# A change to a kernel

A Trainium2 kernel in Tile for eight cores. Each change is traced through the code before it is run; then its result is given, and at the end why.

## The inputs

From the reference program:

~~~python
D_MODEL = 1024
BATCH = 1
SEQ = 2048
DEPTH = 1
MIX_WIDTH = D_MODEL
ATT_WIDTH = MIX_WIDTH // 2
RWKV_WIDTH = MIX_WIDTH - ATT_WIDTH
HD_ATT = 64
H_ATT = ATT_WIDTH // HD_ATT
HD_RWKV = 64
H_RWKV = RWKV_WIDTH // HD_RWKV
Q_LORA = 256
KV_LATENT = 128
IDX_HEADS = 8
IDX_DIM = 64
TOPK_MAX = 256
Q_BLOCK = 128
NUM_BUCKETS = 32
MAX_DISTANCE = 128
DECAY_LORA = 64
AAA_LORA = 64
GATE_LORA = 160
GN_EPS = 64e-5
ATT_COLS = Q_LORA + KV_LATENT + IDX_DIM + IDX_HEADS
RWKV_COLS = 3 * RWKV_WIDTH + DECAY_LORA + AAA_LORA + GATE_LORA
IN_COLS = ATT_COLS + RWKV_COLS
D_FF = -(-8 * D_MODEL // 768) * 256
NORM_EPS = 1e-6
kernel_name = "hybrid_dsa_rwkv7_sandwich_adaln"
~~~

## The kernel

This version passes the check below. Parts that the changes do not touch are left out, as marked.

~~~python
import contextlib
import ml_dtypes
import numpy as np
import concourse.bass as bass
import concourse.tile as tile
from concourse import mybir
from concourse.kernels.custom_comms.mesh import tile_mesh_allgather_device, tile_mesh_alltoall_device
F32 = mybir.dt.float32
BF = mybir.dt.bfloat16
FH = mybir.dt.float16
FR = mybir.dt.float32r
AF = mybir.ActivationFunctionType
OP = mybir.AluOpType
AX = mybir.AxisListType
GROUPS = [list(range(8))]
ALL8 = ("core_a", "core_b", "hbm")
NBIS = 13
DFF = 2816
NFT = DFF // 128
def input_shard_spec():
    return {"ada_w": (None, None, ALL8), "ada_b": (None, ALL8)}
def _t5_bucket(rel):
    nf = np.maximum(rel, 1).astype(np.float32)
    large = 16 + (np.log(nf / np.float32(16)) / np.float32(np.log(8.0)) * np.float32(16)).astype(np.int32)
    return np.where(rel < 16, rel, np.minimum(large, 31))
def _consts():
# ... lines 27 to 37 left out
    D = np.zeros((128, 8, 128))
# ... lines 39 to 42 left out
    E = np.zeros((128, 16))
    E[p, p % 16] = 1
    cols["E"] = E
    F = np.zeros((128, 8))
# ... lines 47 to 52 left out
    for par in range(2):
# ... lines 54 to 62 left out
class Arena:
    def __init__(self, pool, base, size):
        self.pool, self.cur, self.end, self.tags = pool, base, base + size, {}
    def __call__(self, shape, dt, name, tag=None, bufs=1, size=0):
        tag = tag or name
        if tag not in self.tags:
            n = mybir.dt.size(dt)
            for d in shape[1:]:
                n *= d
            n = max(size, (n + 31) // 32 * 32)
            self.tags[tag] = self.cur, bufs
            self.cur += n * bufs
            assert self.cur <= self.end, (name, self.cur, self.end)
        off, bufs = self.tags[tag]
        return self.pool.tile(shape, dt, name=name, tag=tag, bufs=bufs, offset=off)
def kernel(tc, ins, outs):
    with contextlib.ExitStack() as es:
        _kernel(tc, ins, outs, es)
def _kernel(tc, ins, outs, es):
    nc = tc.nc
    pid = nc.partition_id()
    V, S, G, PE = nc.vector, nc.scalar, nc.gpsimd, nc.tensor
    dma = nc.sync.dma_start
    def mm(out, lhsT, rhs, start, stop):
        PE.matmul(out, lhsT, rhs, start=start, stop=stop, skip_group_check=True)
    carr, coff = _consts()
    cdram = nc.inline_tensor(carr.astype(ml_dtypes.bfloat16), name="kconst_b")
# ... lines 90 to 104 left out
    ohdram = nc.inline_tensor(oh.astype(ml_dtypes.bfloat16), name="kconst_oh")
    big = es.enter_context(tc.sbuf_pool(name="big", bufs=1))
    pp = es.enter_context(tc.psum_pool(name="pp", bufs=1))
    KB = 1024
    cp = Arena(big, 0 * KB, 44 * KB)
    attw = Arena(big, 44 * KB, 28 * KB)
    qsE = Arena(big, 72 * KB, 12 * KB)
    qs = Arena(big, 84 * KB, 56 * KB)
    qsB = Arena(big, 178 * KB, 28 * KB)
    rkA = Arena(big, 72 * KB, 8 * KB)
    rkB = Arena(big, 80 * KB, 28 * KB)
    rkC = Arena(big, 92 * KB, 16 * KB)
    scA = Arena(big, 108 * KB, 32 * KB)
    early = Arena(big, 140 * KB, 38 * KB)
    ew = Arena(big, 178 * KB, 12 * KB)
    ixS = Arena(big, 116 * KB, 8 * KB)
    ixr = Arena(big, 124 * KB, 4 * KB)
    ck = Arena(big, 194 * KB, 12 * KB)
    cr = Arena(big, 140 * KB, 28 * KB)
    cs = Arena(big, 168 * KB, 30 * KB)
    wk2 = Arena(big, 128 * KB, 12 * KB)
    fwA = Arena(big, 140 * KB, 25 * KB)
    fwX = Arena(big, 108 * KB, 16 * KB)
    fwW = Arena(big, 165 * KB, 40 * KB)
    fwD = Arena(big, 72 * KB, 55 * KB)
    fwO = Arena(big, 165 * KB, 32 * KB)
    PSB = {"ps": (0, 4), "wide": (0, 2), "acc": (8192, 1), "tp": (10240, 1), "r": (12288, 2)}
    def ps(tag="ps", dt=F32):
        off, bufs = PSB[tag]
        n = (512 if dt == F32 else 1024) * (2 if tag == "wide" else 1)
        return pp.tile([128, n], dt, name="ps_" + tag, tag=tag, bufs=bufs, offset=off)
    pos = {}
    def load_rows(part, dst, names, q):
        n = 0
        for name in names:
            src = ins[name]
            if len(src.shape) == 3:
                src = src.rearrange("o h d -> o (h d)")
            ln = src.shape[1]
            full, rem = ln // 128, ln % 128
            if full:
                q.dma_start(out=dst[n:n + full, :], in_=src[:, 0:full * 128].rearrange("o (a p) -> (o a) p", p=128))
            if rem:
                q.dma_start(out=dst[n + full:n + full + 1, 0:rem], in_=src[:, full * 128:ln])
            pos[name] = (part, n)
            n += full + (1 if rem else 0)
        return n
    tabw = cp([1, 8], F32, "tabw")
    V.memset(tabw[:], 0.0)
    S.activation(tabw[:, 0:1], tabw[:, 1:2], AF.Exp)
    crow = cp([14, 128], BF, "crow")
    load_rows(0, crow, ["c", "ada_b"], nc.scalar)
    kb = cp([128, carr.shape[1]], BF, "kb")
    nc.scalar.dma_start(out=kb[:, 0:256], in_=cdram[:, 0:256])
    ada = qs([128, 8, 768], BF, "ada")
    adv = ins["ada_w"][0].rearrange("(k p) c -> p k c", p=128)
    for kt in range(0, 8, 2):
        dma(out=ada[:, kt:kt + 2, :], in_=adv[:, kt:kt + 2, :])
    vrow = [cp([128, 128], BF, f"vrow{i}") for i in range(2)]
    for i in range(2):
        G.memset(vrow[i][:], 0.0)
    load_rows(0, vrow[0], ["mix_pre_norm", "idx_k_norm", "kv_norm", "q_norm"], nc.sync)
    xc = qs([128, 2, 1024], BF, "xc")
    xi = cp([128, 2, 1024], BF, "xi")
    xcv = ins["x"].rearrange("o (r t p) d -> p (o r) t d", r=8, t=2)
    xiv = ins["x"].rearrange("o (t q r) d -> q t (o r) d", t=2, r=8)
    for t in range(2):
        dma(out=xc[:, t, :], in_=xcv[:, bass.ds(pid, 1), t, :].rearrange("q o d -> q (o d)"))
    for t in range(2):
        dma(out=xi[:, t, :], in_=xiv[:, t, bass.ds(pid, 1), :].rearrange("q o d -> q (o d)"))
    watt = qs([128, 8, 464], BF, "watt")
    win = ins["w_in"][0].rearrange("(k p) c -> p k c", p=128)
    for kt in range(0, 8, 4):
        dma(out=watt[:, kt:kt + 4, 8:464], in_=win[:, kt:kt + 4, 0:456])
    G.tensor_copy(watt[:, :, 0:8], watt[:, :, 456:464])
    kf = cp([128, c32.shape[1]], F32, "kf")
    dma(out=kf[:], in_=cdram32[:, :])
    rt = cp([128, 2], F32, "rt")
    dma(out=rt[:], in_=rdram[bass.ds(pid, 1), :, :].rearrange("o p c -> p (o c)"))
    xp = qs([1, 1024], BF, "xp")
    dma(out=xp[:], in_=ins["x"][0, bass.ds((pid * 256 + 2047) % 2048, 1), :])
    load_rows(1, vrow[1], ["w0", "a0", "k_k", "k_a", "r_k", "ln_x_gain", "ln_x_bias", "mu_shift", "ffn_pre_norm", "mix_post_norm", "ffn_post_norm"], nc.sync)
    wiq = qs([128, 2, 512], BF, "wiq")
    dma(out=wiq[:], in_=ins["w_idx_q"][0].rearrange("(k p) h d -> p k (h d)", p=128))
    wrk = early([128, 8, 1824], BF, "wrk")
    for kt in range(4):
        dma(out=wrk[:, kt, :], in_=win[:, kt, 456:2280])
    def K(name):
        a, n = coff[name]
        return kb[:, a:a + n]
    identb = K("ident")
    id32 = cp([128, 128], F32, "id32")
    V.tensor_copy(id32[:], identb)
    ident32 = id32[:]
    ident16 = cp([128, 128], FH, "ident16")
    V.tensor_copy(ident16[:], identb)
    smask = cp([128, 1024], BF, "smask")
    G.memset(smask[:], 1.0)
# ... lines 203 to 205 left out
    def rsqrt(out, in_):
        n = 1
        for d in in_.shape[1:]:
            n *= d
        G.tensor_tensor(out, in_, nhalf[:in_.shape[0], :n], op=OP.pow)
    def C(name, i=0, n=1):
        part, o = pos[name]
        return cv[:, 128 * part + o + i:128 * part + o + i + n]
    def row_stat(src, npart, ncol, inv_n, eps, out, tag):
        junk = cp([128, 1024], BF, "junk", bufs=1)
        S.activation(junk[:npart, :ncol], src, AF.Square, accum_out=out)
        V.tensor_scalar(out, out, inv_n, eps, op0=OP.mult, op1=OP.add)
        rsqrt(out, out)
    def rst(tag="rs", bufs=4):
        return cp([128, 1], F32, tag, bufs=bufs)
    def norm_x(xt, tag):
        rs = rst(tag, 1)
        row_stat(xt, 128, 1024, 1.0 / 1024, 1e-6, rs[:], tag)
        xn = qsB([128, 1024], F32, "xn" + tag)
        V.tensor_scalar(xn[:], xt, rs[:], None, op0=OP.mult)
        return xn
    pst = ps("ps", BF)
    PE.transpose(pst[:, :14], crow[:], identb[0:14, 0:14])
    ccol = cp([128, 14], F32, "ccol")
    V.tensor_copy(ccol[:], pst[:, :14])
# ... lines 231 to 233 left out
    V.scalar_tensor_tensor(sc32[:], th[:], 1.0, ccol[:, 0:8], op0=OP.add, op1=OP.mult)
    V.tensor_scalar(sc32[:], sc32[:], 0.5, None, op0=OP.mult)
    schl = cp([128, 8, 2], FH, "schl")
    V.tensor_copy(schl[:, :, 0], sc32[:])
    V.tensor_tensor(schl[:, :, 1], sc32[:], schl[:, :, 0], op=OP.subtract)
    psm = ps()
    for kt in range(8):
        for j in range(6):
            mm(psm[:, 2 * j:2 * j + 2], ada[:, kt, 128 * j:128 * j + 128], schl[:, kt, :], kt == 0 and j == 0, kt == 7)
    mod_my = cp([128, 6], F32, "mod_my")
    V.tensor_reduce(mod_my[:], psm[:, 0:12].rearrange("p (j t) -> p j t", t=2), axis=AX.X, op=OP.add)
    V.tensor_tensor(mod_my[:], mod_my[:], ccol[:, 8:14], op=OP.add)
    mod = cp([128, 8, 6], F32, "mod")
    tile_mesh_allgather_device(tc, mod[:], mod_my[:], "R p f -> S p R f", replica_groups=GROUPS)
    modv = mod[:].rearrange("p r j -> p (r j)")
    cv = cp([128, 256], F32, "cv")
    cvb = cp([128, 16], BF, "cvb")
    def load_cv(part):
        pst2 = ps("tp", BF)
        PE.transpose(pst2[:, :128], vrow[part][:], identb)
        V.tensor_copy(cv[:, 128 * part:128 * part + 128], pst2[:, :128])
        if part == 0:
            V.tensor_copy(cvb[:], pst2[:, :16])
    load_cv(0)
    xns = {}
# ... lines 259 to 267 left out
    def norm_T(nm, hi, lo, coloff):
        for q in range(4):
            p = ps()
            for k in range(2):
                for t in range(2):
                    PE.transpose(p[:, 256 * k + 128 * t:256 * k + 128 * t + 128], xns[nm, t][:, 128 * (2 * q + k):128 * (2 * q + k) + 128], ident32)
            for k in range(2):
                kt = 2 * q + k
                h32 = qs([128, 256], F32, "h32", bufs=4)
                if k == 0:
                    S.activation(h32[:], p[:, 256 * k:256 * k + 256], AF.Identity, bias=modv[:, kt:kt + 1], scale=s_m[:, kt:kt + 1])
                else:
                    V.tensor_scalar(h32[:], p[:, 256 * k:256 * k + 256], s_m[:, kt:kt + 1], modv[:, kt:kt + 1], op0=OP.mult, op1=OP.add)
                hs = hi[:, kt, coloff:coloff + 256]
                G.tensor_copy(hs, h32[:])
                V.tensor_tensor(lo[:, kt, :], h32[:], hs, op=OP.subtract)
    norm_T("c", hc_hi, hc_lo, 1)
    ikn = cp([128, 1], F32, "ikn")
# ... lines 286 to 290 left out
    for kt in range(8):
# ... lines 292 to 295 left out
    for t in range(2):
# ... lines 297 to 311 left out
        p3 = ps("tp", FH)
        PE.transpose(p3[:, 0:128], kv_my[:, 256 + 128 * t:384 + 128 * t], ident16[:])
        V.tensor_copy(kv_my[:, 128 * t:128 * t + 128], p3[:, 0:128])
    kvg = cp([128, 8, 768], FH, "kvg")
    tile_mesh_allgather_device(tc, kvg[:], kv_my[:], "R p f -> S p R f", replica_groups=GROUPS)
    G.dma_start(out=kb[:, 256:], in_=cdram[:, 256:])
    wuq = qsE([128, 2, 512], BF, "wuq")
    G.dma_start(out=wuq[:], in_=ins["w_uq"][0].rearrange("(k p) h d -> p k (h d)", p=128))
    wuk = qsE([128, 8, 64], BF, "wuk")
    G.dma_start(out=wuk[:], in_=ins["w_uk"][0].rearrange("h c d -> c h d"))
    rb = qsE([32, 8], BF, "rb")
    G.dma_start(out=rb[:], in_=ins["rel_bias"][:, :])
    ohw = qsE([32, 376], BF, "ohw")
    G.dma_start(out=ohw[:], in_=ohdram[:, bass.ds(7 - pid, 376)])
    wuv = attw([128, 8, 64], BF, "wuv")
    G.dma_start(out=wuv[:], in_=ins["w_uv"][0].rearrange("h c d -> c h d"))
    for kt in range(4, 8):
        G.dma_start(out=wrk[:, kt, :], in_=win[:, kt, 456:2280])
    wdu = early([128, 512], BF, "wdu")
    G.dma_start(out=wdu[0:64, :], in_=ins["w_decay_up"][0])
    G.dma_start(out=wdu[64:128, :], in_=ins["w_aaa_up"][0])
    wgu = early([128, 2, 512], BF, "wgu")
    G.dma_start(out=wgu[:, 0, :], in_=ins["w_gate_up"][0, 0:128, :])
    G.dma_start(out=wgu[0:32, 1, :], in_=ins["w_gate_up"][0, 128:160, :])
    norm_T("i", hi_hi, hi_lo, 0)
    xpr = rst("xpr", 1)
    row_stat(xp[:], 1, 1024, 1.0 / 1024, 1e-6, xpr[0:1], "xpr")
    xpn = qsB([1, 1024], FH, "xpn")
    V.tensor_scalar(xpn[:], xp[:], xpr[0:1], None, op0=OP.mult)
    pxp = ps("r")
    for k in range(8):
        mm(pxp[:, 2 * k:2 * k + 1], xpn[:, 128 * k:128 * k + 128], ident16[0:1, 0:1], True, True)
    hp = cp([128, 8], F32, "hp")
    V.tensor_tensor(hp[:], pxp[:, 0:16].rearrange("p (k t) -> p k t", t=2)[:, :, 0], s_m[:], op=OP.mult)
    V.tensor_tensor(hp[:], hp[:], modv[:, 0:8], op=OP.add)
    V.tensor_scalar(hc_hi[:, :, 0], hp[:], rt[:, 1:2], None, op0=OP.mult)
    cq_hi = qsE([128, 2, 256], FH, "cq_hi")
    cq_lo = qs([128, 2, 256], FH, "cq_lo")
    iqT = attw([128, 2, 8, 128], FH, "iqT")
    iqlo = attw([64, 2, 8, 128], FH, "iqlo")
    qaT = attw([128, 2, 8, 128], FH, "qaT")
    kvg8 = cp([128, 1], F32, "kvg8")
    V.tensor_scalar(kvg8[:], C("kv_norm"), 0.125, None, op0=OP.mult)
    aiw = cp([128, 2, 8], F32, "aiw")
    sgs, cqns, ps0 = [], [], []
    for t in range(2):
        p = ps()
        ps0.append(p)
        for kt in range(8):
            for lo in (0, 1):
                l = (hi_lo if lo else hi_hi)[:, kt, 128 * t:128 * t + 128]
                mm(p[:, 0:264], l, watt[:, kt, 0:264], lo == 0 and kt == 0, lo == 1 and kt == 7)
    for t in range(2):
        p = ps0[t]
        rq = rst()
        row_stat(p[:, 8:264], 128, 256, 1.0 / 256, 1e-6, rq[:], "rq")
        cqn = qs([128, 256], F32, "cqn", bufs=2)
        V.tensor_scalar(cqn[:], p[:, 8:264], rq[:], None, op0=OP.mult)
        cqns.append(cqn)
    for t in range(2):
        p5 = ps()
        for k in range(2):
            PE.transpose(p5[:, 128 * k:128 * k + 128], cqns[t][:, 128 * k:128 * k + 128], ident32)
        for k in range(2):
            cqT = qs([128, 128], F32, "cqT", bufs=4)
            V.tensor_scalar(cqT[:], p5[:, 128 * k:128 * k + 128], C("q_norm", k), None, op0=OP.mult)
            S.activation(cq_hi[:, k, 128 * t:128 * t + 128], p5[:, 128 * k:128 * k + 128], AF.Copy, scale=C("q_norm", k))
            V.tensor_tensor(cq_lo[:, k, 128 * t:128 * t + 128], cqT[:], cq_hi[:, k, 128 * t:128 * t + 128], op=OP.subtract)
        sg = cp([128, 8], F32, "sg", bufs=2)
        sgs.append(sg)
        V.tensor_scalar(sg[:], ps0[t][:, 0:8], 0.0, 2.0, op0=OP.is_ge, op1=OP.mult)
        V.tensor_scalar(sg[:], sg[:], -1.0, None, op0=OP.add)
        V.tensor_tensor(aiw[:, t, :], ps0[t][:, 0:8], sg[:], op=OP.mult)
    iq32s, iqhls, iqls = [], [], []
# ... lines 386 to 398 left out
        p7 = ps("ps", FH)
# ... lines 400 to 402 left out
        p8 = ps("ps", FH)
# ... lines 404 to 407 left out
    pw = ps("ps", BF)
# ... lines 409 to 430 left out
    def proj(i, m):
        p = ps("r")
        for kt in range(8):
            mm(p[:m, 0:257], wrk[:, kt, 128 * i:128 * i + m], hc_hi[:, kt, :], kt == 0, kt == 7)
        return p
    load_cv(1)
    omu = cp([128, 15], F32, "omu")
    V.tensor_scalar(omu[:], C("mu_shift", 0, 15), -1.0, 1.0, op0=OP.mult, op1=OP.add)
    def shifted(i, m, out):
        p = proj(i, m)
        s1 = ew([128, 257], F32, "s1", bufs=1)
        S.activation(s1[:m], p[:m, 0:257], AF.Copy, scale=C("mu_shift", i)[:m])
        V.scalar_tensor_tensor(out, p[:m, 1:257], omu[:m, i:i + 1], s1[:m, 0:256], op0=OP.mult, op1=OP.add)
# ... lines 444 to 456 left out
    tokV = rkA([128, 2, 4, 128], BF, "tokV")
    At, Kt, Btl, Kh, Bh = [ck(A4, BF, nm) for nm in ("At", "Kt", "Btl", "Kh", "Bh")]
    GC = cp([128, 4, 4], F32, "GC")
    hw0 = cp([128, 8], F32, "hw0")
    V.tensor_scalar(hw0[:, 0:4], C("w0", 0, 4), 0.5, None, op0=OP.mult)
    V.tensor_scalar(hw0[:, 4:8], C("a0", 0, 4), 0.5, None, op0=OP.mult)
    ka = cp([128, 8], F32, "ka")
    V.tensor_scalar(ka[:, 0:4], C("k_a", 0, 4), 0.5, None, op0=OP.mult)
    V.tensor_scalar(ka[:, 4:8], C("k_a", 0, 4), -0.5, 1.0, op0=OP.mult, op1=OP.add)
    CD = -0.5 * float(np.exp(-0.5))
    k_ = ew(A4, FH, "k_")
    kk = ew(A4, FH, "kk")
    kk2 = ew(A4, BF, "kk2", tag="kk2")
    tha = ew(A4, FH, "tha")
    ld = rkB(A4, F32, "ld")
    L = rkB(A4, F32, "L")
    lp = rkB(A4, F32, "lp")
    Gf = rkB(A4, BF, "Gf")
    Gi = rkB(A4, BF, "Gi")
    Gp = rkB(A4, BF, "Gp")
    r_ = rkB(A4, FH, "r_")
    t1 = rkB(A4, FH, "t1")
    k2 = rkB(A4, FH, "k2")
    bb = rkB(A4, FH, "bb")
    rkk = rkB(A4, BF, "rkk")
    pnt = ps("r")
    for a in range(4):
        shifted(4 + a, 128, k_[:, a, :])
        V.tensor_scalar(kk[:, a, :], k_[:, a, :], C("k_k", a), None, op0=OP.mult)
        S.activation(kk2[:, a, :], kk[:, a, :], AF.Square)
        for t in range(2):
            mm(pnt[:, 8 * t + 2 * a:8 * t + 2 * a + 2], kk2[:, a, 128 * t:128 * t + 128], K("hsel"), True, True)
    ninv = cp([128, 16], F32, "ninv")
    V.tensor_scalar(ninv[:], pnt[:, 0:16], 1e-24, None, op0=OP.max)
    rsqrt(ninv[:], ninv[:])
    nex = ew([128, 16, 64], FH, "nex", tag="kk2")
    G.tensor_copy(nex[:], ninv[:].unsqueeze(2).to_broadcast([128, 16, 64]))
    for a in range(4):
        pz = ps("r")
        mm(pz[:, 0:256], wdu[0:64, 128 * a:128 * a + 128], wa[0:64, :], True, True)
        S.activation(ld[:, a, :], pz[:, 0:256], AF.Tanh, scale=0.5, bias=hw0[:, a:a + 1])
        pa = ps("r")
        mm(pa[:, 0:256], wdu[64:128, 128 * a:128 * a + 128], wa[64:128, :], True, True)
        S.activation(tha[:, a, :], pa[:, 0:256], AF.Tanh, scale=0.5, bias=hw0[:, 4 + a:5 + a])
        V.tensor_scalar(t1[:, a, :], tha[:, a, :], ka[:, a:a + 1], ka[:, 4 + a:5 + a], op0=OP.mult, op1=OP.add)
    f2 = lambda T: T[:].rearrange("p a t -> p (a t)")
    V.tensor_scalar(f2(ld), f2(ld), CD, CD, op0=OP.mult, op1=OP.add)
    V.tensor_tensor_scan(f2(L), smask[:], f2(ld), 0.0, op0=OP.mult, op1=OP.add)
    S.activation(f2(Gf), f2(L), AF.Exp)
    S.activation(f2(Gi), f2(L), AF.Exp, scale=-1.0)
    G.tensor_tensor(f2(lp), f2(L), f2(ld), op=OP.subtract)
    S.activation(f2(Gp), f2(lp), AF.Exp)
    S.activation(GC[:], L[:].rearrange("p a (c t) -> p a c t", t=64)[:, :, :, 63], AF.Exp)
    V.tensor_tensor(f2(k2), f2(k_), f2(t1), op=OP.mult)
    V.tensor_scalar(f2(tha), f2(tha), 0.5, 0.5, op0=OP.mult, op1=OP.add)
    for a in range(4):
        shifted(a, 128, r_[:, a, :])
    for a in range(4):
        shifted(8 + a, 128, Vt[:, a, :])
    for half in range(2):
        pkn = ps("r")
        for a in (2 * half, 2 * half + 1):
            for t in range(2):
                o = 256 * (a - 2 * half) + 128 * t
                mm(pkn[:, o:o + 128], nex[:, 8 * t + 2 * a:8 * t + 2 * a + 2, :].rearrange("p a n -> p (a n)"), ident16[:], True, True)
        h2 = lambda T: T[:, 2 * half:2 * half + 2, :].rearrange("p a t -> p (a t)")
        V.tensor_tensor(h2(kk), h2(kk), pkn[:], op=OP.mult)
    V.tensor_tensor(f2(bb), f2(kk), f2(tha), op=OP.mult)
    V.scalar_tensor_tensor(f2(At), f2(kk), -1.0, f2(Gp), op0=OP.mult, op1=OP.mult)
    V.tensor_tensor(f2(Btl), f2(bb), f2(Gi), op=OP.mult)
    V.tensor_tensor(f2(Kt), f2(k2), f2(Gi), op=OP.mult)
    V.tensor_tensor(f2(Rt), f2(r_), f2(Gf), op=OP.mult)
    c4 = lambda T: T[:].rearrange("p a (c t) -> p (a c) t", t=64)
    gcb = GC[:].rearrange("p a c -> p (a c)").unsqueeze(2).to_broadcast([128, 16, 64])
    G.tensor_tensor(c4(Bh), c4(Btl), gcb, op=OP.mult)
    G.tensor_tensor(c4(Kh), c4(Kt), gcb, op=OP.mult)
    for a in range(4):
        V.scalar_tensor_tensor(rkk[:, a, :], r_[:, a, :], C("r_k", a), k2[:, a, :], op0=OP.mult, op1=OP.mult)
        pbn = ps("r")
        mm(pbn[:, 0:256], K("blk1"), rkk[:, a, :], True, True)
        V.tensor_tensor(bv[:, a, :], pbn[:, 0:256], Vt[:, a, :], op=OP.mult)
        pg = ps("r")
        mm(pg[:, 0:256], wgu[:, 0, 128 * a:128 * a + 128], gd[:, 0, :], True, False)
        mm(pg[:, 0:256], wgu[0:32, 1, 128 * a:128 * a + 128], gd[0:32, 1, :], False, True)
        S.copy(gT[:, a, :], pg[:, 0:256])
    tok = {"V": tokV}
    for nm, src in (("A", At), ("V", Vt), ("B", Bh), ("K", Kh)):
        dst = tokV if nm == "V" else cr([128, 2, 4, 128], BF, "tok" + nm)
        p = ps("r", BF)
        for cpi in range(2):
            for a in range(4):
                o = 128 * (4 * cpi + a)
                PE.transpose(p[:, o:o + 128], src[:, a, 128 * cpi:128 * cpi + 128], identb)
        S.copy(dst[:].rearrange("p c a n -> p (c a n)"), p[:])
        tok[nm] = dst
    PTm = rkB([64, 4, 8, 64], BF, "PTm", tag="ld")
    Qm = rkB([64, 4, 8, 64], BF, "Qm", tag="L")
    DG = cr([64, 4, 8, 64], BF, "DG")
    pgc = ps("r")
    GC64 = cp([64, 2, 4, 4], F32, "GC64")
    for par in range(2):
        mm(pgc[0:64, 16 * par:16 * par + 16], ident32[:, 64 * par:64 * par + 64], GC[:].rearrange("p a c -> p (a c)"), True, True)
    V.tensor_copy(GC64[:].rearrange("p e a c -> p (e a c)"), pgc[0:64, 0:32])
    for c in range(4):
        G.tensor_tensor(DG[:, c].rearrange("p (a e) n -> p e a n", e=2), ident32[0:64, 0:64].unsqueeze(1).unsqueeze(1).to_broadcast([64, 2, 4, 64]),
                        GC64[:, :, :, c].unsqueeze(3).to_broadcast([64, 2, 4, 64]), op=OP.mult)
    def v4(p):
        return p[:].rearrange("p (a n) -> p a n", a=4)
    P4 = [128, 4, 128]
    grp = {}
    def chunk_group(cpi, par):
        sl = lambda T, a: T[64 * par:64 * par + 64, a, 128 * cpi:128 * cpi + 128]
        tk = lambda nm, a: tok[nm][:, cpi, a, 64 * par:64 * par + 64]
        def four(f):
            p = ps("r")
            for a in range(4):
                f(p[:, 128 * a:128 * a + 128], a)
            return p
        def masked(lh, rh, mask, dst):
            p = four(lambda o, a: mm(o, sl(lh, a), sl(rh, a), True, True))
            V.tensor_tensor(dst[:], v4(p), K(mask).unsqueeze(1).to_broadcast(P4), op=OP.mult)
            return dst
        gi = 2 * cpi + par
        N = masked(At, Btl, "mlow", cr(P4, BF, "N0", bufs=2))
        NT = masked(Btl, At, "mup", cr(P4, BF, "NT0", bufs=2))
        AkT = masked(Kt, At, "mup", cr(P4, BF, "AkT", bufs=2))
        X = cr(P4, BF, "X", bufs=4)
        p = ps("r")
        for a in range(4):
            mm(p[:, 64 * a:64 * a + 64], AkT[:, a, :], tk("V", a), True, True)
        S.copy(X[:, :, 64:128], p[:, 0:256].rearrange("p (a n) -> p a n", a=4))
        G.tensor_copy(X[:, :, 0:64], tok["A"][:, cpi, :, 64 * par:64 * par + 64])
        yield
        for k in range(6):
            p = four(lambda o, a: mm(o, NT[:, a, :], X[:, a, :], True, True))
            Xn = rkC(P4, BF, f"XF{gi}", tag=f"XF{gi}") if k == 5 else cr(P4, BF, "X", bufs=4)
            V.tensor_tensor(Xn[:], v4(p), X[:], op=OP.add)
            X = Xn
            if k < 5:
                pt = four(lambda o, a: mm(o, N[:, a, :], NT[:, a, :], True, True))
                NTn = cr(P4, BF, "NTk", bufs=4)
                S.copy(NTn[:], v4(pt))
                if k < 4:
                    pn = four(lambda o, a: mm(o, NT[:, a, :], N[:, a, :], True, True))
                    Nn = cr(P4, BF, "Nk", bufs=4)
                    S.copy(Nn[:], v4(pn))
                    N = Nn
                NT = NTn
            yield
        RbT = masked(Btl, Rt, "mupi", rkC(P4, BF, f"RbT{gi}"))
        RkT = masked(Kt, Rt, "mupi", rkC(P4, BF, f"RkT{gi}"))
        yield
        for e in range(2):
            c = 2 * cpi + e
            rows = slice(64 * e, 64 * e + 64)
            p = ps("r")
            for a in range(4):
                mm(p[0:64, 128 * a:128 * a + 64], X[rows, a, 0:64], tk("B", a)[rows], True, True)
                mm(p[0:64, 128 * a + 64:128 * a + 128], tk("K", a)[rows], tk("V", a)[rows], True, False)
                mm(p[0:64, 128 * a + 64:128 * a + 128], tk("B", a)[rows], X[rows, a, 64:128], False, True)
            pv = p[0:64].rearrange("p (a n) -> p a n", a=4)
            hsel = lambda T: T[:, c].rearrange("p (a e) n -> p e a n", e=2)[:, par]
            V.tensor_tensor(hsel(PTm), pv[:, :, 0:64], hsel(DG), op=OP.add)
            S.copy(hsel(Qm), pv[:, :, 64:128])
        FT = rkC([64, 4, 128], BF, f"FT{gi}")
        p = ps("r")
        for a in range(4):
            mm(p[0:64, 128 * a:128 * a + 128], X[:, a, 0:64], RbT[:, a, :], True, False)
            mm(p[0:64, 128 * a:128 * a + 128], K("sel")[:, 64 * par:64 * par + 64], Rt[:, a, 128 * cpi:128 * cpi + 128], False, True)
        S.copy(FT[:], p[0:64].rearrange("p (a n) -> p a n", a=4))
        grp[cpi, par] = (X, RbT, RkT, FT)
    for cpi in range(2):
        gens = [chunk_group(cpi, par) for par in range(2)]
        while gens:
            for g in list(gens):
                if next(g, 1):
                    gens.remove(g)
    XB = cs([64, 8, 128], BF, "XB", bufs=2)
    G.memset(XB[:, :, 64:128], 0.0)
    G.tensor_copy(XB[:, :, 0:64], ident32[0:64, 0:64].unsqueeze(1).to_broadcast([64, 8, 64]))
    for c in range(4):
        XBn = cs([64, 8, 128], BF, "XB", bufs=2)
        for hf in range(2):
            p = ps("r")
            for h in range(4 * hf, 4 * hf + 4):
                mm(p[0:64, 128 * (h - 4 * hf):128 * (h - 4 * hf) + 128], PTm[:, c, h, :], XB[:, h, :], True, True)
            pv = p[0:64].rearrange("p (a n) -> p a n", a=4)
            S.copy(XBn[:, 4 * hf:4 * hf + 4, 0:64], pv[:, :, 0:64])
            V.tensor_tensor(XBn[:, 4 * hf:4 * hf + 4, 64:128], pv[:, :, 64:128], Qm[:, c, 4 * hf:4 * hf + 4, :], op=OP.add)
        XB = XBn
    st_my = cs([64, 2, 8, 64], BF, "st_my")
    p = ps("r", BF)
    for h in range(8):
        PE.transpose(p[0:64, 64 * h:64 * h + 64], XB[:, h, 0:64], identb[0:64, 0:64])
    S.copy(st_my[:, 0].rearrange("p h n -> p (h n)"), p[0:64, 0:512])
    G.tensor_copy(st_my[:, 1], XB[:, :, 64:128])
    stg = cs([64, 8, 1024], BF, "stg")
    tile_mesh_allgather_device(tc, stg[:], st_my[:].rearrange("p a h n -> p (a h n)"), "R p f -> S p R f", replica_groups=GROUPS)
    Sall = cs([64, 8, 512], BF, "Sall")
    G.memset(Sall[:, 0, :], 0.0)
    G.tensor_copy(Sall[:, 1, :], stg[:, 0, 512:1024])
    for R in range(1, 7):
        p = ps("r")
        for h in range(8):
            mm(p[0:64, 64 * h:64 * h + 64], stg[:, R, 64 * h:64 * h + 64], Sall[:, R, 64 * h:64 * h + 64], True, True)
        V.tensor_tensor(Sall[:, R + 1, :], p[0:64, :], stg[:, R, 512:1024], op=OP.add)
    Sc = rkB([64, 4, 512], BF, "Sc", tag="lp")
    V.tensor_copy(Sc[:, 0, :], Sall[:, bass.ds(pid, 1), :].rearrange("p o n -> p (o n)"))
    for c in range(3):
        p = ps("r")
        for h in range(8):
            mm(p[0:64, 64 * h:64 * h + 64], PTm[:, c, h, :], Sc[:, c, 64 * h:64 * h + 64], True, True)
        V.tensor_tensor(Sc[:, c + 1, :], p[0:64, :], Qm[:, c].rearrange("p h n -> p (h n)"), op=OP.add)
    yr_my = cp([128, 8, 4, 32], BF, "yr_my")
    for cpi in range(2):
        p = ps("r")
        for h in range(8):
            a, par = h // 2, h % 2
            X, RbT, RkT, FT = grp[cpi, par]
            mm(p[:, 64 * h:64 * h + 64], RkT[:, a, :], tokV[:, cpi, a, 64 * par:64 * par + 64], True, False)
            mm(p[:, 64 * h:64 * h + 64], RbT[:, a, :], X[:, a, 64:128], False, False)
            for e in range(2):
                mm(p[64 * e:64 * e + 64, 64 * h:64 * h + 64], FT[:, a, 64 * e:64 * e + 64], Sc[:, 2 * cpi + e, 64 * h:64 * h + 64], False, e == 1)
        p8 = p[:].rearrange("p (h i) -> p h i", h=8)
        mean = cp([128, 8], F32, "gmean", bufs=2)
        V.tensor_reduce(mean[:], p8, axis=AX.X, op=OP.add, negate=True)
        V.tensor_scalar(mean[:], mean[:], 1.0 / 64, None, op0=OP.mult)
        yc = cs([128, 8, 64], F32, "yc", tag="stg")
        V.tensor_tensor(yc[:], p8, mean[:].unsqueeze(2).to_broadcast([128, 8, 64]), op=OP.add)
        sq = cs([128, 8, 64], F32, "sq", tag="Sall")
        S.activation(sq[:], yc[:], AF.Square)
        va = cp([128, 8], F32, "gva", bufs=2)
        V.tensor_reduce(va[:], sq[:], axis=AX.X, op=OP.add)
        V.tensor_scalar(va[:], va[:], 1.0 / 64, 64e-5, op0=OP.mult, op1=OP.add)
        rsqrt(va[:], va[:])
        yn = cs([128, 8, 64], FH, "yn", tag="XB")
        V.tensor_tensor(yn[:], yc[:], va[:].unsqueeze(2).to_broadcast([128, 8, 64]), op=OP.mult)
        pt = ps("r", FH)
        for a in range(4):
            PE.transpose(pt[:, 128 * a:128 * a + 128], yn[:, 2 * a:2 * a + 2, :].rearrange("p h i -> p (h i)"), ident16[:])
        y = cs([128, 4, 128], FH, "y", tag="st_my")
        for a in range(4):
            S.activation(y[:, a, :], pt[:, 128 * a:128 * a + 128], AF.Identity, bias=C("ln_x_bias", a), scale=C("ln_x_gain", a))
        V.tensor_tensor(y[:], y[:], bv[:, :, 128 * cpi:128 * cpi + 128], op=OP.add)
        V.tensor_tensor(yr_my[:, :, :, 16 * cpi:16 * cpi + 16].rearrange("p s a m -> p a m s"), y[:].rearrange("p a (m s) -> p a m s", s=8), gT[:, :, 128 * cpi:128 * cpi + 128].rearrange("p a (m s) -> p a m s", s=8), op=OP.mult)
    yrT = cp([128, 8, 4, 32], BF, "yrT")
    tile_mesh_alltoall_device(tc, yrT[:].rearrange("p s a m -> p s (a m)"), yr_my[:].rearrange("p s a m -> p s (a m)"), replica_groups=GROUPS)
# ... lines 704 to 706 left out
    for t in range(2):
        sE = cp([128, 8, 16], BF, "sE", bufs=2)
        G.tensor_tensor(sE[:], K("E").unsqueeze(1).to_broadcast([128, 8, 16]), sgs[t][:].unsqueeze(2).to_broadcast([128, 8, 16]), op=OP.mult)
        p4 = ps("tp")
        mm(p4[:, 0:8], sE[:].rearrange("p h i -> p (h i)"), K("F"), True, True)
        sgc = cp([128, 8], F32, "sgc", bufs=2)
        V.tensor_copy(sgc[:], p4[:, 0:8])
        V.tensor_tensor(Sj[:, t], K("D").rearrange("p (j q) -> p j q", j=8), sgc[:].unsqueeze(2).to_broadcast([128, 8, 128]), op=OP.mult)
    scA.tags.update(pen=(108 * KB, 1), sc2=(116 * KB, 1), cjunk=(124 * KB, 1), score0=(128 * KB, 1), score1=(132 * KB, 1))
    pen = scA([128, 2, 1024], F32, "pen")
    itmp = scA([128, 1024], F32, "itmp", tag="score0")
    G.iota(itmp[:], pattern=[[1, 1024]], base=0, channel_multiplier=0, allow_small_or_imprecise_dtypes=True)
    itm2 = scA([128, 1024], F32, "itm2", tag="score1", size=8 * KB)
    G.iota(itm2[:], pattern=[[1, 1024]], base=0, channel_multiplier=-8, allow_small_or_imprecise_dtypes=True)
    V.tensor_scalar(pen[:, 0, :], itmp[:], -1e-30, None, op0=OP.mult)
    V.tensor_scalar(itmp[:], itmp[:], 1024.0, -1e-30, op0=OP.add, op1=OP.mult)
    V.tensor_scalar(itm2[:], itm2[:], rt[:, 0:1], -1e30, op0=OP.is_gt, op1=OP.mult)
    V.tensor_tensor(pen[:, 1, :], itmp[:], itm2[:], op=OP.add)
    def keyaps(base, k0, n):
        r = []
        k = k0
        while k < k0 + n:
            if k % 256 == 0 and k0 + n - k >= 256:
                m = (k0 + n - k) // 256
                r.append((k - k0, 256 * m, kvg[:, k // 256:k // 256 + m, base:base + 256]))
                k += 256 * m
            else:
                r.append((k - k0, 128, kvg[:, k // 256, base + k % 256:base + k % 256 + 128]))
                k += 128
        return r
# ... lines 737 to 739 left out
    def idx_scores(t):
        bnd = cp([128, 4], F32, f"bnd{t}")
        nch = 2 * (t + 1)
        for c in range(nch):
            scps = ps("acc" if c % 2 == 0 else "tp")
            js = [j for j in range(7, -1, -1) if 128 * (8 * t + j + 1) > 512 * c]
            for j in js:
                n = min(512, 128 * (8 * t + j + 1) - 512 * c)
                p = ps()
                for o, w, ap in keyaps(512, 512 * c, n):
                    mm(p[:, o:o + w], iqT[:, t, j, :], ap, o == 0, False)
                for o, w, ap in keyaps(512, 512 * c, n):
                    mm(p[:, o:o + w], iqlo[:, t, j, :], ap[0:64], False, True)
                rhi = ixr([128, 512], FR, "rhi", bufs=2)
                if j % 4 == 3:
                    V.tensor_scalar(rhi[:, :n], p[:, :n], 0.0, None, op0=OP.max)
                else:
                    S.activation(rhi[:, :n], p[:, :n], AF.Relu)
                mm(scps[:, :n], Sj[:, t, j, :], rhi[:, :n], j == js[0], j == js[-1])
            V.tensor_reduce(bnd[:, c:c + 1], scps[:], axis=AX.X, op=OP.max, apply_absolute_value=True)
            diag = c >= 2 * t
            pc = pen[:, 1 if diag else 0, 512 * (c % 2):512 * (c % 2) + 512]
            V.tensor_tensor(score[t][:, 512 * c:512 * c + 512], scps[:], pc, op=OP.add)
        B = Bs[:, t:t + 1]
        V.tensor_reduce(B, bnd[:, 0:nch], axis=AX.X, op=OP.max)
        V.tensor_scalar(B, B, 1.01, 1e-20, op0=OP.mult, op1=OP.add)
    def bisect():
        ZE, ZS = 1e-26, 2.0 ** -88
        n2 = lambda nm: cp([128, 2], F32, nm)
        tt_, uv, u0, u1, z, sc, w = [n2(nm) for nm in ("tt_", "uv", "u0", "u1", "z", "sc", "w")]
        kk_, dd, ee = kf[:, 48:50], kf[:, 50:52], kf[:, 52:54]
        stp = cp([128, 32, 2], F32, "stp")
        def count():
            jk = scA([128, 1024], BF, "cjunk0", tag="cjunk")
            jka = scA([128, 2048], BF, "cjunk1", tag="sc2")
            S.activation(jka[:], score[1][:], AF.Sign, bias=tt_[:, 1:2], scale=-1.0, accum_out=uv[:, 1:2])
            V.tensor_scalar(jk[:], score[0][:], tt_[:, 0:1], 0.0, op0=OP.is_ge, op1=OP.add, accum_out=uv[:, 0:1])
        def above(out):
            V.tensor_tensor(out, uv[:], kk_, op=OP.is_ge)
            V.tensor_tensor(out, out, dd, op=OP.mult)
            V.tensor_tensor(out, out, ee, op=OP.add)
# ... lines 781 to 784 left out
        V.tensor_tensor(tt_[:], tt_[:], u0[:], op=OP.mult)
        V.tensor_scalar(tt_[:], tt_[:], -ZE, None, op0=OP.add)
        count()
        above(u1[:])
# ... lines 789 to 881 left out
    def out_heads(t):
        for a in range(4):
            p = ps()
            for e in range(2):
                mm(p[64 * e:64 * e + 64, 0:128], wuv[:, 2 * a + e, :], oT[:, 2 * a + e, 128 * t:128 * t + 128], True, True)
            S.copy(yT[:, a, 128 * t:128 * t + 128], p[:, 0:128])
# ... lines 888 to 891 left out
    V.scalar_tensor_tensor(s_f[:], modv[:, 32:40], 1.0, C("ffn_pre_norm", 0, 8), op0=OP.add, op1=OP.mult)
    g_m = cp([128, 8], F32, "g_m")
    V.tensor_tensor(g_m[:], modv[:, 16:24], C("mix_post_norm", 0, 8), op=OP.mult)
    g_f = cp([128, 8], F32, "g_f")
    V.tensor_tensor(g_f[:], modv[:, 40:48], C("ffn_post_norm", 0, 8), op=OP.mult)
    def bcast_rows(col, nm):
        o = fwA([128, 1024], BF, nm)
        for q in range(2):
            p = ps("r")
            for k in range(4):
                dg = cp([128, 128], FH, "dg", bufs=2)
                V.tensor_scalar(dg[:], identb, col[:, 4 * q + k:4 * q + k + 1], None, op0=OP.mult)
                mm(p[:, 128 * k:128 * k + 128], K("ones"), dg[:], True, True)
            S.copy(o[:, 512 * q:512 * q + 512], p[:])
        return o
# ... lines 907 to 914 left out
        dma(out=wot[:], in_=wo[:, k:k + 2, :])
# ... lines 916 to 930 left out
        pmx = [ps("ps"), ps("ps")]
# ... lines 932 to 958 left out
        dma(out=wg2[:], in_=wgv[:, :, 128 * f:128 * f + 256])
        wu2 = fwW([128, 8, 256], BF, "wu2", tag="ws", bufs=10)
        dma(out=wu2[:], in_=wuv_[:, :, 128 * f:128 * f + 256])
        wd2 = fwD([128, 2, 1024], BF, "wd2", tag="wd2", bufs=11)
        G.dma_start(out=wd2[:], in_=wdv[:, f:f + 2, :])
        wts.append((wg2, wu2, wd2))
    def gate_up(f, c0, nc_):
        wg2, wu2, wd2 = wts[f // 2]
        e = f % 2
        p = ps()
        for kt in range(8):
            mm(p[:, 0:nc_], wg2[:, kt, 128 * e:128 * e + 128], hfT[:, kt, c0:c0 + nc_], kt == 0, kt == 7)
        for kt in range(8):
            mm(p[:, 256:256 + nc_], wu2[:, kt, 128 * e:128 * e + 128], hfT[:, kt, c0:c0 + nc_], False, kt == 7)
        sl_ = fwA([128, 256], F32, "sl_", bufs=3)
        S.activation(sl_[:, :nc_], p[:, 0:nc_], AF.Tanh, scale=0.5)
        V.scalar_tensor_tensor(sl_[:, :nc_], sl_[:, :nc_], 1.0, p[:, 0:nc_], op0=OP.add, op1=OP.mult)
        V.scalar_tensor_tensor(actT[:, f, c0:c0 + nc_], sl_[:, :nc_], 0.5, p[:, 256:256 + nc_], op0=OP.mult, op1=OP.mult)
    def down(f, t, pf):
        for q in range(2):
            mm(pf[q][:], actT[:, f, 128 * t:128 * t + 128], wts[f // 2][2][:, f % 2, 512 * q:512 * q + 512], f == 0, f == NFT - 1)
# ... lines 980 to 1009 left out
~~~

## The check

Each version is built for the chip and then run in the instruction-level simulator with its race detector on. The run must end, and the outputs must be finite and agree with the reference within bounds. A version can fail by a data race, a semaphore race, a deadlock, NaN or inf, wrong values, a read of memory that it has not written, or a refusal by the build. The simulator fills memory that was never written with NaN and refuses most reads of bytes that still belong to an earlier tile. Tile gives a tile its slot at its first write; tiles of one tag take their slots in the order in which the code first writes them, while other ready work may be reordered; a deadlock over slots is found when the kernel is built.

## Change 1, to the kernel above

~~~diff
--- before.py
+++ after.py
@@ -113,6 +113,7 @@
     qsB = Arena(big, 178 * KB, 28 * KB)
     rkA = Arena(big, 72 * KB, 8 * KB)
     rkB = Arena(big, 80 * KB, 28 * KB)
+    rkP = Arena(big, 80 * KB, 8 * KB)
     rkC = Arena(big, 92 * KB, 16 * KB)
     scA = Arena(big, 108 * KB, 32 * KB)
     early = Arena(big, 140 * KB, 38 * KB)
@@ -176,19 +177,14 @@
     win = ins["w_in"][0].rearrange("(k p) c -> p k c", p=128)
     for kt in range(0, 8, 4):
         dma(out=watt[:, kt:kt + 4, 8:464], in_=win[:, kt:kt + 4, 0:456])
-    G.tensor_copy(watt[:, :, 0:8], watt[:, :, 456:464])
     kf = cp([128, c32.shape[1]], F32, "kf")
     dma(out=kf[:], in_=cdram32[:, :])
     rt = cp([128, 2], F32, "rt")
     dma(out=rt[:], in_=rdram[bass.ds(pid, 1), :, :].rearrange("o p c -> p (o c)"))
     xp = qs([1, 1024], BF, "xp")
     dma(out=xp[:], in_=ins["x"][0, bass.ds((pid * 256 + 2047) % 2048, 1), :])
-    load_rows(1, vrow[1], ["w0", "a0", "k_k", "k_a", "r_k", "ln_x_gain", "ln_x_bias", "mu_shift", "ffn_pre_norm", "mix_post_norm", "ffn_post_norm"], nc.sync)
     wiq = qs([128, 2, 512], BF, "wiq")
-    dma(out=wiq[:], in_=ins["w_idx_q"][0].rearrange("(k p) h d -> p k (h d)", p=128))
     wrk = early([128, 8, 1824], BF, "wrk")
-    for kt in range(4):
-        dma(out=wrk[:, kt, :], in_=win[:, kt, 456:2280])
     def K(name):
         a, n = coff[name]
         return kb[:, a:a + n]
@@ -246,6 +242,12 @@
     mod = cp([128, 8, 6], F32, "mod")
     tile_mesh_allgather_device(tc, mod[:], mod_my[:], "R p f -> S p R f", replica_groups=GROUPS)
     modv = mod[:].rearrange("p r j -> p (r j)")
+    V.tensor_copy(wiq[0:1, 0, 0:8], mod[0:1, :, 0])
+    V.tensor_copy(wrk[0:1, :, 0], mod[0:1, :, 0])
+    load_rows(1, vrow[1], ["w0", "a0", "k_k", "k_a", "r_k", "ln_x_gain", "ln_x_bias", "mu_shift", "ffn_pre_norm", "mix_post_norm", "ffn_post_norm"], nc.sync)
+    dma(out=wiq[:], in_=ins["w_idx_q"][0].rearrange("(k p) h d -> p k (h d)", p=128))
+    for kt in range(4):
+        dma(out=wrk[:, kt, :], in_=win[:, kt, 456:2280])
     cv = cp([128, 256], F32, "cv")
     cvb = cp([128, 16], BF, "cvb")
     def load_cv(part):
@@ -345,6 +347,7 @@
     V.tensor_tensor(hp[:], pxp[:, 0:16].rearrange("p (k t) -> p k t", t=2)[:, :, 0], s_m[:], op=OP.mult)
     V.tensor_tensor(hp[:], hp[:], modv[:, 0:8], op=OP.add)
     V.tensor_scalar(hc_hi[:, :, 0], hp[:], rt[:, 1:2], None, op0=OP.mult)
+    V.tensor_copy(watt[:, :, 0:8], watt[:, :, 456:464])
     cq_hi = qsE([128, 2, 256], FH, "cq_hi")
     cq_lo = qs([128, 2, 256], FH, "cq_lo")
     iqT = attw([128, 2, 8, 128], FH, "iqT")
@@ -490,6 +493,7 @@
     V.tensor_scalar(ninv[:], pnt[:, 0:16], 1e-24, None, op0=OP.max)
     rsqrt(ninv[:], ninv[:])
     nex = ew([128, 16, 64], FH, "nex", tag="kk2")
+    G.tensor_scalar(ninv[:], ninv[:], -1.0, None, op0=OP.mult)
     G.tensor_copy(nex[:], ninv[:].unsqueeze(2).to_broadcast([128, 16, 64]))
     for a in range(4):
         pz = ps("r")
@@ -508,7 +512,7 @@
     S.activation(f2(Gp), f2(lp), AF.Exp)
     S.activation(GC[:], L[:].rearrange("p a (c t) -> p a c t", t=64)[:, :, :, 63], AF.Exp)
     V.tensor_tensor(f2(k2), f2(k_), f2(t1), op=OP.mult)
-    V.tensor_scalar(f2(tha), f2(tha), 0.5, 0.5, op0=OP.mult, op1=OP.add)
+    V.tensor_scalar(f2(tha), f2(tha), -0.5, -0.5, op0=OP.mult, op1=OP.add)
     for a in range(4):
         shifted(a, 128, r_[:, a, :])
     for a in range(4):
@@ -522,7 +526,7 @@
         h2 = lambda T: T[:, 2 * half:2 * half + 2, :].rearrange("p a t -> p (a t)")
         V.tensor_tensor(h2(kk), h2(kk), pkn[:], op=OP.mult)
     V.tensor_tensor(f2(bb), f2(kk), f2(tha), op=OP.mult)
-    V.scalar_tensor_tensor(f2(At), f2(kk), -1.0, f2(Gp), op0=OP.mult, op1=OP.mult)
+    V.tensor_tensor(f2(At), f2(kk), f2(Gp), op=OP.mult)
     V.tensor_tensor(f2(Btl), f2(bb), f2(Gi), op=OP.mult)
     V.tensor_tensor(f2(Kt), f2(k2), f2(Gi), op=OP.mult)
     V.tensor_tensor(f2(Rt), f2(r_), f2(Gf), op=OP.mult)
@@ -531,7 +535,9 @@
     G.tensor_tensor(c4(Bh), c4(Btl), gcb, op=OP.mult)
     G.tensor_tensor(c4(Kh), c4(Kt), gcb, op=OP.mult)
     for a in range(4):
-        V.scalar_tensor_tensor(rkk[:, a, :], r_[:, a, :], C("r_k", a), k2[:, a, :], op0=OP.mult, op1=OP.mult)
+        V.tensor_scalar(rkk[:, a, :], r_[:, a, :], C("r_k", a), None, op0=OP.mult)
+    G.tensor_tensor(f2(rkk), f2(rkk), f2(k2), op=OP.mult)
+    for a in range(4):
         pbn = ps("r")
         mm(pbn[:, 0:256], K("blk1"), rkk[:, a, :], True, True)
         V.tensor_tensor(bv[:, a, :], pbn[:, 0:256], Vt[:, a, :], op=OP.mult)
@@ -549,8 +555,7 @@
                 PE.transpose(p[:, o:o + 128], src[:, a, 128 * cpi:128 * cpi + 128], identb)
         S.copy(dst[:].rearrange("p c a n -> p (c a n)"), p[:])
         tok[nm] = dst
-    PTm = rkB([64, 4, 8, 64], BF, "PTm", tag="ld")
-    Qm = rkB([64, 4, 8, 64], BF, "Qm", tag="L")
+    PQ = rkP([64, 4, 8, 128], BF, "PQ")
     DG = cr([64, 4, 8, 64], BF, "DG")
     pgc = ps("r")
     GC64 = cp([64, 2, 4, 4], F32, "GC64")
@@ -577,8 +582,12 @@
             V.tensor_tensor(dst[:], v4(p), K(mask).unsqueeze(1).to_broadcast(P4), op=OP.mult)
             return dst
         gi = 2 * cpi + par
-        N = masked(At, Btl, "mlow", cr(P4, BF, "N0", bufs=2))
         NT = masked(Btl, At, "mup", cr(P4, BF, "NT0", bufs=2))
+        N = cr(P4, BF, "N0", bufs=2)
+        p = ps("r", BF)
+        for a in range(4):
+            PE.transpose(p[:, 128 * a:128 * a + 128], NT[:, a, :], identb)
+        S.copy(N[:].rearrange("p a n -> p (a n)"), p[:, 0:512])
         AkT = masked(Kt, At, "mup", cr(P4, BF, "AkT", bufs=2))
         X = cr(P4, BF, "X", bufs=4)
         p = ps("r")
@@ -588,9 +597,12 @@
         G.tensor_copy(X[:, :, 0:64], tok["A"][:, cpi, :, 64 * par:64 * par + 64])
         yield
         for k in range(6):
-            p = four(lambda o, a: mm(o, NT[:, a, :], X[:, a, :], True, True))
+            p = ps("r")
+            mm(p[:], identb, X[:].rearrange("p a n -> p (a n)"), True, False)
+            for a in range(4):
+                mm(p[:, 128 * a:128 * a + 128], NT[:, a, :], X[:, a, :], False, True)
             Xn = rkC(P4, BF, f"XF{gi}", tag=f"XF{gi}") if k == 5 else cr(P4, BF, "X", bufs=4)
-            V.tensor_tensor(Xn[:], v4(p), X[:], op=OP.add)
+            (V.tensor_copy if k % 2 else S.copy)(Xn[:], v4(p))
             X = Xn
             if k < 5:
                 pt = four(lambda o, a: mm(o, N[:, a, :], NT[:, a, :], True, True))
@@ -610,14 +622,14 @@
             c = 2 * cpi + e
             rows = slice(64 * e, 64 * e + 64)
             p = ps("r")
+            hsel = lambda T: T[:, c].rearrange("p (a e) n -> p e a n", e=2)[:, par]
+            pv = p[0:64].rearrange("p (a n) -> p a n", a=4)
+            mm(pv[:, :, 0:64], identb[0:64, 0:64], hsel(DG), True, False)
             for a in range(4):
-                mm(p[0:64, 128 * a:128 * a + 64], X[rows, a, 0:64], tk("B", a)[rows], True, True)
-                mm(p[0:64, 128 * a + 64:128 * a + 128], tk("K", a)[rows], tk("V", a)[rows], True, False)
+                mm(p[0:64, 128 * a:128 * a + 64], X[rows, a, 0:64], tk("B", a)[rows], False, True)
+                mm(p[0:64, 128 * a + 64:128 * a + 128], tk("K", a)[rows], tk("V", a)[rows], False, False)
                 mm(p[0:64, 128 * a + 64:128 * a + 128], tk("B", a)[rows], X[rows, a, 64:128], False, True)
-            pv = p[0:64].rearrange("p (a n) -> p a n", a=4)
-            hsel = lambda T: T[:, c].rearrange("p (a e) n -> p e a n", e=2)[:, par]
-            V.tensor_tensor(hsel(PTm), pv[:, :, 0:64], hsel(DG), op=OP.add)
-            S.copy(hsel(Qm), pv[:, :, 64:128])
+            S.copy(hsel(PQ), pv)
         FT = rkC([64, 4, 128], BF, f"FT{gi}")
         p = ps("r")
         for a in range(4):
@@ -638,11 +650,11 @@
         XBn = cs([64, 8, 128], BF, "XB", bufs=2)
         for hf in range(2):
             p = ps("r")
+            pv = p[0:64].rearrange("p (a n) -> p a n", a=4)
+            mm(pv[:, :, 64:128], identb[0:64, 0:64], PQ[:, c, 4 * hf:4 * hf + 4, 64:128], True, False)
             for h in range(4 * hf, 4 * hf + 4):
-                mm(p[0:64, 128 * (h - 4 * hf):128 * (h - 4 * hf) + 128], PTm[:, c, h, :], XB[:, h, :], True, True)
-            pv = p[0:64].rearrange("p (a n) -> p a n", a=4)
-            S.copy(XBn[:, 4 * hf:4 * hf + 4, 0:64], pv[:, :, 0:64])
-            V.tensor_tensor(XBn[:, 4 * hf:4 * hf + 4, 64:128], pv[:, :, 64:128], Qm[:, c, 4 * hf:4 * hf + 4, :], op=OP.add)
+                mm(p[0:64, 128 * (h - 4 * hf):128 * (h - 4 * hf) + 128], PQ[:, c, h, 0:64], XB[:, h, :], False, True)
+            (V.tensor_copy if hf else S.copy)(XBn[:, 4 * hf:4 * hf + 4, :], pv)
         XB = XBn
     st_my = cs([64, 2, 8, 64], BF, "st_my")
     p = ps("r", BF)
@@ -657,16 +669,18 @@
     G.tensor_copy(Sall[:, 1, :], stg[:, 0, 512:1024])
     for R in range(1, 7):
         p = ps("r")
+        mm(p[0:64, :], identb[0:64, 0:64], stg[:, R, 512:1024], True, False)
         for h in range(8):
-            mm(p[0:64, 64 * h:64 * h + 64], stg[:, R, 64 * h:64 * h + 64], Sall[:, R, 64 * h:64 * h + 64], True, True)
-        V.tensor_tensor(Sall[:, R + 1, :], p[0:64, :], stg[:, R, 512:1024], op=OP.add)
+            mm(p[0:64, 64 * h:64 * h + 64], stg[:, R, 64 * h:64 * h + 64], Sall[:, R, 64 * h:64 * h + 64], False, True)
+        S.copy(Sall[:, R + 1, :], p[0:64, :])
     Sc = rkB([64, 4, 512], BF, "Sc", tag="lp")
     V.tensor_copy(Sc[:, 0, :], Sall[:, bass.ds(pid, 1), :].rearrange("p o n -> p (o n)"))
     for c in range(3):
         p = ps("r")
+        mm(p[0:64, :], identb[0:64, 0:64], PQ[:, c, :, 64:128], True, False)
         for h in range(8):
-            mm(p[0:64, 64 * h:64 * h + 64], PTm[:, c, h, :], Sc[:, c, 64 * h:64 * h + 64], True, True)
-        V.tensor_tensor(Sc[:, c + 1, :], p[0:64, :], Qm[:, c].rearrange("p h n -> p (h n)"), op=OP.add)
+            mm(p[0:64, 64 * h:64 * h + 64], PQ[:, c, h, 0:64], Sc[:, c, 64 * h:64 * h + 64], False, True)
+        S.copy(Sc[:, c + 1, :], p[0:64, :])
     yr_my = cp([128, 8, 4, 32], BF, "yr_my")
     for cpi in range(2):
         p = ps("r")
@@ -751,10 +765,7 @@
                 for o, w, ap in keyaps(512, 512 * c, n):
                     mm(p[:, o:o + w], iqlo[:, t, j, :], ap[0:64], False, True)
                 rhi = ixr([128, 512], FR, "rhi", bufs=2)
-                if j % 4 == 3:
-                    V.tensor_scalar(rhi[:, :n], p[:, :n], 0.0, None, op0=OP.max)
-                else:
-                    S.activation(rhi[:, :n], p[:, :n], AF.Relu)
+                S.activation(rhi[:, :n], p[:, :n], AF.Relu)
                 mm(scps[:, :n], Sj[:, t, j, :], rhi[:, :n], j == js[0], j == js[-1])
             V.tensor_reduce(bnd[:, c:c + 1], scps[:], axis=AX.X, op=OP.max, apply_absolute_value=True)
             diag = c >= 2 * t
~~~

### Trace

1. The diff in order.
- A new arena `rkP` covers 80 to 88 KB.
- The `watt` head copy moves from G to V, after `hp`.
- `load_rows(1)`, the `wiq` load and four `wrk` loads move behind the first allgather. Two small V writes from `mod` precede them.
- `ninv` is negated on G, the `tha` affine is negated, and `At` loses its -1.
- `rkk` becomes a V scale plus a G multiply by `k2`.
- `PTm` and `Qm` (tags ld, L) become one tile `PQ`.
- `N` becomes a PE transpose of `NT` through tag r.
- The `X` add becomes an identity matmul, drained by S or V.
- The P/Q step, `XB`, `Sall` and `Sc` fold their adds into PSUM by identity matmuls.
- The `rhi` relu runs only on S.

2. Space for `PQ`. `[64, 4, 8, 128]` in BF is 4*8*128*2 = 8192 bytes per partition, exactly the arena. `rkB` starts at 80 KB. `ld` takes 4*256*4 = 4096 bytes (80 to 84), `L` 84 to 88, `lp` 88 to 92. So `PQ` covers only `ld` and `L`. Their last readers are the scan, `lp`, the exps and `GC`, all before the group stage. `Sc` under tag lp starts at 88 KB, clear of it.

3. Moved loads. Is anything read before it is written? On the printed lines `pos` is read only inside `C`, which slices `cv`, and `cv` is created after the new position. `vrow[1]` is read in `load_cv(1)`, much later. `wiq[0:1, 0, 0:8]` and `mod[0:1, :, 0]` are both [1, 8], as is `wrk[0:1, :, 0]`. The DMAs then overwrite all of `wiq` and `wrk` kt 0 to 3, while G's later loads overwrite kt 4 to 7, including the stub column. The gate waits on an allgather that needs none of these loads, so no cycle appears.

4. `watt[:, :, 0:8]`. The printed reader is `mm(p[:, 0:264], l, watt[:, kt, 0:264], ...)`, after the moved copy in program order, so the dependency is tracked. The source 456:464 comes from `win` columns 448:456, loaded earlier. The key projection's lines are left out, and whether they read columns 0:8 cannot be seen.

5. Signs. `nex` now carries -1/norm, so `kk` is negated. `At = kk * Gp` equals the former -kk*Gp. `bb` is (-kk) times -(0.5*tha + 0.5), the old value. `t1` reads `tha` before its affine. `ninv` is negated after `rsqrt` and before `nex`, and all operands are SBUF, legal for G.

6. `rkk`. V writes `r_ * r_k` in BF, then G multiplies all four slices by `k2`, before the new loop's matmuls read it. This adds one BF rounding. `k2` is complete by then.

7. `N` by transpose. `NT = (Btl^T At) * mup`, and its transpose is `At^T Btl` under the transposed mask. The masks are built in left-out lines; their names and use as N and NT imply mirrored masks. `ps("r", BF)` is [128, 1024], 2 KB, one bank. The transposes fill 0:512, which S reads. `N0` keeps two slots, one per generator.

8. `X` step, k = 0, 3, 5. `mm(p[:], identb, X..., True, False)` clears the bank's bits, writes 512 columns and sets them. Four matmuls with start False then add NT^T X on columns 128a:128a+128. Every operand spans partitions 0:128, so these are full-height matmuls. Drains go to S at k = 0 and V at k = 3 and 5. The result is X + NT^T X, as before.

9. P/Q step, arithmetic. `hsel(DG)` is [64, 4, 64] and `pv[:, :, 0:64]` is [64, 4, 64], 256 columns with bits set. The B product adds to DG. The K/V matmul with start False meets clear bits at 128a+64 and overwrites, then the B/X matmul adds. `S.copy(hsel(PQ), pv)` has [64, 4, 128] on both sides. The values match the old ones if the writes land in order.

10. P/Q step, where in the array? With e = 0, `rows` is 0:64, and the seed uses `identb[0:64, 0:64]` with `hsel(DG)` on partitions 0:64, the same row tile. With e = 1, `rows` is 64:128. The seed still reads partitions 0:64, row tile 0, while `X[rows, a, 0:64]`, `tk("B", a)[rows]` and `tk("K", a)[rows]` start at partition 64, row tile 64. All of them write `p[0:64, ...]`, the same bank (6 or 7) and quadrants 0 and 1.

11. Does anything separate those two? The seed streams 256 columns, and the next matmul uses disjoint array rows. The Trainium skill's tensor engine page says matmuls on distinct row groups overlap, starting about 4 ns apart. Its PSUM page says different row tiles must not access one bank at the same time, that software must synchronise them, and that such writes raise a collision at 4 or more columns. No other engine's instruction sits between the seed and the a = 0 product, both are on PE, and between two PE instructions Tile leaves only queue order. That order does not keep these writes apart. The a = 0 product also adds to columns the seed is still writing.

12. Did the old code already do this? At e = 1 every old writer of that bank used rows 64:128. The gate pair (K = 128, then 0:32), the index pair (128, then 0:64) and the output pair (128, then `FT` on 64) share row 0, so those cannot run side by side. `pz` and `pa` use separate tiles. The disjoint pair is new with this seed.

13. `XB`, `Sall`, `Sc`. Seeds and products all read partitions 0:64, one row tile. In `XB`, the seed sets only columns 64:128 of each block; the 128-wide product overwrites 0:64 and adds on 64:128. For `Sall`, R = 1 and R = 6 seed the full 512 columns and then add eight products. `Sc` at c = 2 does likewise from `PQ[:, 2, :, 64:128]`. All PQ slices are written by four groups of two e steps.

14. `rhi` on S only writes FR from PSUM, as three of four trips did already.

15. Weighing. Space, signs, moved loads and accumulation bits hold on the printed lines. What remains is the e = 1 seed from row tile 0 into a bank written next from row tile 64 with no wait, present in each of the four groups. The forecast is a PSUM bank conflict between PE writes. The doubt is whether the simulator models overlap of row tiles; if it runs PE matmuls strictly one after another, the values are right and the version passes.

Verdict before the run: it fails with a data race (chance of passing: 36 in 100).

### Result

The version failed with a data race.

~~~text
concourse.bass_interp.WorkerRaceCondition: Worker process crashed during simulation: 1 (exit code 1), 2 (exit code 1), 3 (exit code 1), 4 (exit code 1), 5 (exit code 1), 6 (exit code 1), 7 (exit code 1), 8 (exit code 1)
Worker 1 raised bass_rust.PsumBankConflict: PSUM bank conflict (core 0): PE WRITE(ps_r_1455) and the earlier PE WRITE(ps_r_1455) both use PSUM bank 6, partitions 0-31, and nothing orders them: the earlier instruction is PE instruction #1436 and engine PE is only synchronized with PE instructions through #1408. PSUM collision: two Tensor Engine matmuls from different row tiles (stationary operands at SBUF partitions 0 and 64, tiling mode 64x64) write the same PSUM bank quadrant (partitions 0-63 and 0-63) without ordering. The PE array runs different row tiles of one tiling mode concurrently; on [cut]
Prior Instruction I-1456 :  PE Matmult wait:S[DVE_88]>=190 out=[dt.float32@ps_r_1455_set:[[512, 64], [128, 4], [1, 64]]] in=[dt.bfloat16@DG_1122_set+512:[[2048, 64], [128, 4], [1, 64]], dt.bfloat16@kb_113_set:[[3098, 64], [1, 64]]] start_tensor_calc=True stop_tensor_calc=False tile_size=(64, 64) tile_position=(0, 0) ldweights=False  layer=timed_kernel
Current Instruction I-1457 :  PE Matmult out=[dt.float32@ps_r_1455_set:[[512, 64], [1, 64]]] in=[dt.bfloat16@tokB_1099_set+65536:[[1024, 64], [1, 64]], dt.bfloat16@XF0_1402_set+32768:[[512, 64], [1, 64]]] start_tensor_calc=False stop_tensor_calc=True tile_size=(64, 64) tile_position=(64, 0) ldweights=False  layer=timed_kernel
Prior Instruction Traceback:
File "kernel.py", line 80, in kernel
_kernel(tc, ins, outs, es)
File "kernel.py", line 644, in _kernel
if next(g, 1):
File "kernel.py", line 627, in chunk_group
mm(pv[:, :, 0:64], identb[0:64, 0:64], hsel(DG), True, False)
~~~

## Trying a fix

Steps 10 and 11 found this. I-1456 is the `DG` seed from partitions 0:64, tile (0, 0); I-1457 is the `tokB`/`XF0` product from 64:128, tile (64, 0); both write bank 6. The seed needs operands on `rows`, so odd `c` needs `DG` on 64:128.

~~~diff
--- before.py
+++ after.py
@@ -557,13 +557,15 @@
         tok[nm] = dst
     PQ = rkP([64, 4, 8, 128], BF, "PQ")
-    DG = cr([64, 4, 8, 64], BF, "DG")
+    DG = cr([128, 4, 8, 64], BF, "DG")
     pgc = ps("r")
-    GC64 = cp([64, 2, 4, 4], F32, "GC64")
+    GC64 = cp([128, 2, 4, 4], F32, "GC64")
     for par in range(2):
         mm(pgc[0:64, 16 * par:16 * par + 16], ident32[:, 64 * par:64 * par + 64], GC[:].rearrange("p a c -> p (a c)"), True, True)
-    V.tensor_copy(GC64[:].rearrange("p e a c -> p (e a c)"), pgc[0:64, 0:32])
+    for e in range(2):
+        V.tensor_copy(GC64[64 * e:64 * e + 64].rearrange("p e a c -> p (e a c)"), pgc[0:64, 0:32])
     for c in range(4):
-        G.tensor_tensor(DG[:, c].rearrange("p (a e) n -> p e a n", e=2), ident32[0:64, 0:64].unsqueeze(1).unsqueeze(1).to_broadcast([64, 2, 4, 64]),
-                        GC64[:, :, :, c].unsqueeze(3).to_broadcast([64, 2, 4, 64]), op=OP.mult)
+        hr = slice(64 * (c % 2), 64 * (c % 2) + 64)
+        G.tensor_tensor(DG[hr, c].rearrange("p (a e) n -> p e a n", e=2), ident32[hr, hr].unsqueeze(1).unsqueeze(1).to_broadcast([64, 2, 4, 64]),
+                        GC64[hr, :, :, c].unsqueeze(3).to_broadcast([64, 2, 4, 64]), op=OP.mult)
     def v4(p):
         return p[:].rearrange("p (a n) -> p a n", a=4)
@@ -625,5 +627,5 @@
             hsel = lambda T: T[:, c].rearrange("p (a e) n -> p e a n", e=2)[:, par]
             pv = p[0:64].rearrange("p (a n) -> p a n", a=4)
-            mm(pv[:, :, 0:64], identb[0:64, 0:64], hsel(DG), True, False)
+            mm(pv[:, :, 0:64], identb[rows, rows], hsel(DG)[rows], True, False)
             for a in range(4):
                 mm(p[0:64, 128 * a:128 * a + 64], X[rows, a, 0:64], tk("B", a)[rows], False, True)
~~~

With c = 2 * cpi + e, the parity of `c` equals `e`, so the seed and all products of one bank start at partition 64 * e and stay in queue order. `DG` keeps 4096 bytes per partition and `GC64` 128, so no offset moves. The unwritten halves of `DG` are never read. The new risk is the copy from PSUM partitions 0:64 to SBUF 64:128, or a later fault hidden until now. A pass is likely. Chance of passing: 83 in 100.

The patched version passed the check.

The run confirms the cure in the simulator; the patched version was not run on a chip. Seed and products now share a row tile at both values of `e`, with no wait added between them and no part of the change given up. The price is one more V copy and a `DG` half used in each chunk. Another place to mend was the drain, with `DG` added by V again, which would give up that folded add. No hunk was run alone.

## Why change 1 failed

Queue order does not keep two PE writes to one bank and quadrant apart when they come from different row tiles of one tiling mode. The rule is in the message and on the Trainium skill's PSUM page. Before the change V added `DG` after the products, so every matmul into that PSUM tile had its operands on `rows`.

A chip is exposed too: that page measured error 1004 for such writes at four or more columns per matmul, and the seed writes 256 and the product after it 64.

The trace in hindsight. The forecast was right, by the right cause. Steps 10 and 11 decided it, and step 12 rightly found the pair to be new with the seed.

Step 4 left the key projection open and step 7 inferred the mirrored masks from names; both rested on left-out lines. The doubt in step 15, whether the simulator models overlapping row tiles, is settled by the message. The patched version alters only `DG`, `GC64` and the seed, so its pass shows that the check found no fault in the signs, the moved loads or `watt`. It settles nothing about them on the chip.

To carry over. When an add is folded into PSUM as an identity matmul, check, for each value of a loop's row slice, that the seed and the products written to the same bank and quadrant do not come from different row tiles of one tiling mode, unless a wait or an explicit drain separates them. Operands on the same partitions, as in the patch, are one way to meet this.
